# A change to a kernel

A Trainium2 kernel in raw Bass. Each change is traced through the code before it is run; then its result is given, and at the end why.

## The inputs

From the reference program:

~~~python
D_MODEL = 1024
BATCH = 1
SEQ = 256
DEPTH = 1
DEC_BATCH = 1
DEC_SEQ = 1024
PAST_LEN = 128
D_MIX = D_MODEL
POOL_WIDTH = D_MIX // 2
POOL_WINDOWS = (2, 4, 8, 16)
POOL_GROUP = POOL_WIDTH // len(POOL_WINDOWS)
MLSTM_WIDTH = D_MIX - POOL_WIDTH
MLSTM_HEADS = 4
MLSTM_HEAD_DIM = MLSTM_WIDTH // MLSTM_HEADS
CHUNK = 128
N_GATE_COLS = 4 * MLSTM_HEADS
OFF_POOL = 0
OFF_Q = OFF_POOL + POOL_WIDTH
OFF_K = OFF_Q + MLSTM_WIDTH
OFF_V = OFF_K + MLSTM_WIDTH
OFF_O = OFF_V + MLSTM_WIDTH
OFF_G = OFF_O + MLSTM_WIDTH
P_IN = OFF_G + N_GATE_COLS
N_GROUPS = 4
EXPERTS_PER_GROUP = 8
N_EXPERTS = N_GROUPS * EXPERTS_PER_GROUP
TOP_K_INNER = 2
D_EXPERT = D_MODEL // 2
MOE_BLOCK = 128
EPS = 1e-6
kernel_name = "hymba_pool_mlstm_hmoe_encoder"
_drawn_inputs = setup_inputs
def setup_inputs(seed: int = 0) -> dict:
    key = jax.random.key(seed)
    ks = jax.random.split(key, 20)
    f32 = jnp.float32
    nrm = lambda k, shape, s: jax.random.normal(k, shape, f32) * s
    H = MLSTM_HEADS
    i_bias = nrm(ks[6], (DEPTH, 2 * H), 0.1)
    f_bias = jnp.tile(jnp.linspace(3.0, 6.0, H, dtype=f32), 2)[None, :] + nrm(ks[7], (DEPTH, 2 * H), 0.1)
    return {
        "x_prompt": nrm(ks[0], (BATCH, SEQ, D_MODEL), 1.0),
        "x_sample": nrm(ks[1], (DEC_BATCH, DEC_SEQ, D_MODEL), 1.0),
        "norm1_g": 1.0 + nrm(ks[2], (DEPTH, D_MODEL), 0.05),
        "w_in": nrm(ks[3], (DEPTH, D_MODEL, P_IN), D_MODEL ** -0.5),
        "pool_w": nrm(ks[4], (DEPTH, len(POOL_WINDOWS), POOL_GROUP, POOL_GROUP), POOL_GROUP ** -0.5),
        "pool_scale": 1.0 + nrm(ks[5], (DEPTH, POOL_WIDTH), 0.1),
        "gate_b": jnp.concatenate([i_bias, f_bias], axis=-1),
        "head_norm_g": 1.0 + nrm(ks[8], (DEPTH, MLSTM_WIDTH), 0.05),
        "w_out": nrm(ks[9], (DEPTH, D_MIX, D_MODEL), D_MIX ** -0.5),
        "norm2_g": 1.0 + nrm(ks[10], (DEPTH, D_MODEL), 0.05),
        "router_group_w": nrm(ks[11], (DEPTH, D_MODEL, N_GROUPS), D_MODEL ** -0.5),
        "router_group_b": nrm(ks[12], (DEPTH, N_GROUPS), 0.01),
        "router_expert_w": nrm(ks[13], (DEPTH, D_MODEL, N_GROUPS, EXPERTS_PER_GROUP), D_MODEL ** -0.5),
        "router_expert_b": nrm(ks[14], (DEPTH, N_GROUPS, EXPERTS_PER_GROUP), 0.01),
        "expert_w_gate": nrm(ks[15], (DEPTH, N_EXPERTS, D_MODEL, D_EXPERT), D_MODEL ** -0.5),
        "expert_w_up": nrm(ks[16], (DEPTH, N_EXPERTS, D_MODEL, D_EXPERT), D_MODEL ** -0.5),
        "expert_w_down": nrm(ks[17], (DEPTH, N_EXPERTS, D_EXPERT, D_MODEL), D_EXPERT ** -0.5),
        "final_norm_g": 1.0 + nrm(ks[18], (D_MODEL,), 0.05),
    }
def setup_inputs(seed=0):
    import zlib
    import numpy as np
    out = dict(_drawn_inputs(seed))
    spreads = {}
    factors = {'router_group_b': 3.399, 'router_expert_b': 3.554}
    for name, (base, spread) in spreads.items():
        noise = np.random.default_rng([zlib.crc32(name.encode()), seed]).standard_normal(out[name].shape)
        drawn = base * np.exp(spread * noise) if base else spread * noise
        out[name] = __import__('jax').numpy.asarray(drawn.astype(out[name].dtype))
    for name, factor in factors.items():
        out[name] = (out[name] * factor).astype(out[name].dtype)
    return out
~~~

## The kernel

This version passes the check below. Parts that the changes do not touch are left out, as marked.

~~~python
from contextlib import ExitStack
import numpy as np
import concourse.bass as bass
from concourse import mybir
F32 = mybir.dt.float32
F32R = mybir.dt.float32r
BF16 = mybir.dt.bfloat16
I32 = mybir.dt.int32
ALU = mybir.AluOpType
ACT = mybir.ActivationFunctionType
AX = mybir.AxisListType
P = 128
KB = 1024
EPS = 1e-6
MASKED = -1e30
def build(nc, x_prompt, x_sample, norm1_g, w_in, pool_w, pool_scale, gate_b, head_norm_g, w_out,
          norm2_g, router_group_w, router_group_b, router_expert_w, router_expert_b,
          expert_w_gate, expert_w_up, expert_w_down, final_norm_g, y_prompt, y_sample):
    S0, D = x_prompt.shape[1:]
    S1 = x_sample.shape[1]
    T = S0 + S1
    NT = T // P
    C0 = S0 // P
    KD = D // P
    NG = pool_w.shape[1]
    WINDOWS = (2, 4, 8, 16)
    H = head_norm_g.shape[1] // P
    PW, MW = NG * P, H * P
    GR = router_group_w.shape[2]
    EPG = router_expert_w.shape[3]
    E = GR * EPG
    F = expert_w_gate.shape[3]
    KF = F // P
    NL = GR + E
    CAP = T
    SEGS = [(0, 512), (512, 512), (1024, 256)]
    assert (NT, KD, NG, H, KF, E) == (10, 8, 4, 4, 4, 32) and D == 1024
    xn2_dram = nc.dram_tensor("xn2_scratch", (T, D), F32).ap()
    y_dram = nc.dram_tensor("expert_rows", (2 * T + P, D), F32).ap()
    list_dram = nc.dram_tensor("row_lists", (E * CAP, 1), I32).ap()
    pooled_dram = nc.dram_tensor("pooledT", (PW, T), F32).ap()
    ogate_dram = nc.dram_tensor("ogateT", (MW, T), F32).ap()
    def tokens(t, a, b):
        return (a[0, t * P:(t + 1) * P, :] if t < C0 else b[0, (t - C0) * P:(t - C0 + 1) * P, :])
    base = (nc.sbuf_base + 63) // 64 * 64
    top = [base]
    def at(name, off, shape, dt):
        return nc.alloc_sbuf_tensor_at(name, shape, dt, offset=off)
    def const(name, shape, dt=F32):
        size = int(np.prod(shape[1:])) * (2 if dt == BF16 else 4)
        off = top[0]
        top[0] += (size + 31) // 32 * 32
        return at(name, off, shape, dt)
# ... lines 54 to 66 left out
    rbias = const("rbias", [P, NL])
# ... lines 68 to 79 left out
    rt = at("rt", top[0] - 4 * T, [P, 512], F32)
# ... lines 81 to 100 left out
    PADW = 8 + S0 + 8 + S1 + 8
# ... lines 102 to 114 left out
    END = V0 + 8 * KB
# ... lines 116 to 127 left out
    def cbuf(name, shape, dt=F32):
        off = c_off[0]
        c_off[0] += (int(np.prod(shape[1:])) * 4 + 31) // 32 * 32
        return at(name, off, shape, dt)
# ... lines 132 to 142 left out
    def mbuf(name, shape, dt=F32):
        off = m_off[0]
        m_off[0] += (int(np.prod(shape[1:])) * 4 + 31) // 32 * 32
        return at(name, off, shape, dt)
    NST, NRG = 12, 6
# ... lines 148 to 160 left out
    row_g = mbuf("row_g", [P, 2], I32)
# ... lines 162 to 164 left out
    NF = 6
# ... lines 166 to 168 left out
    psum = nc.alloc_psum_tensor("psum", [P, 8, 512], F32)
    def two(i):
        return psum[:, i:i + 2, :]
    ctx = ExitStack()
    with ctx:
        ctx.enter_context(nc.allow_non_contiguous_dma(reason="one word to a partition"))
        def sem(name):
            return ctx.enter_context(nc.semaphore(name))
# ... lines 177 to 191 left out
            sem(n) for n in ("kq_ready", "nm_ready", "uk_done", "wgt_done", "s_done", "kv_ready", "num_done", "state_done", "h_done"))
        wo_load = [sem(f"wo_load{i}") for i in range(2)]
        wohi_done, wolo_done = sem("wohi_done"), sem("wolo_done")
        c_in = [sem(f"c_in{i}") for i in range(2)]
        g2_in = sem("g2_in")
        xc_in = [sem(f"xc_in{i}") for i in range(2)]
        hsum_done, hss_done, hroot_done, hrecip_done, hn_done, hT_ready, mixf_done, mixhi_done, mixlo_done = (
            sem(n) for n in ("hsum_done", "hss_done", "hroot_done", "hrecip_done", "hn_done", "hT_ready", "mixf_done",
                             "mixhi_done", "mixlo_done"))
        out_ready, x1_done, x1root_done, xn2_done, xn2T_ready, xn2T_done, logits_ready = (
            sem(n) for n in ("out_ready", "x1_done", "x1root_done", "xn2_done", "xn2T_ready", "xn2T_done", "logits_ready"))
        xn2_out = [sem(f"xn2_out{i}") for i in range(2)]
        list_out = [sem(f"list_out{i}") for i in range(2)]
        chosen_done, rank_ready, slots_done, count_ready, rounds_done, wexp_done, wts_done = (
            sem(n) for n in ("chosen_done", "rank_ready", "slots_done", "count_ready", "rounds_done", "wexp_done",
                             "wts_done"))
        e_load = [sem(f"e_load{i}") for i in range(NST)]
        ehi_done, elo_done, piece_used, row_load, row_done, rows_copied, gx_load, ext_ready, exhi_done, exlo_done = (
            sem(n) for n in ("ehi_done", "elo_done", "piece_used", "row_load", "row_done", "rows_copied", "gx_load",
                             "ext_ready", "exhi_done", "exlo_done"))
        sg_done, h_ready, ht_ready, hthi_done, htlo_done, y_left, y_right, y_out, row_step = (
            sem(n) for n in ("sg_done", "h_ready", "ht_ready", "hthi_done", "htlo_done", "y_left", "y_right", "y_out",
                             "row_step"))
        f_in = [sem(f"f_in{i}") for i in range(NF)]
        f_out = [sem(f"f_out{i}") for i in range(3)]
        gf_in, f_sum, f_root, f_done = sem("gf_in"), sem("f_sum"), sem("f_root"), sem("f_done")
        pool_past = sem("pool_past")
        dve_step, act_step = sem("dve_step"), sem("act_step")
        block = ctx.enter_context(nc.Block())
        U, G, O, K, Q, VV = 0, NG, NG + 1, NG + 1 + H, NG + 1 + 2 * H, NG + 1 + 3 * H
        NSL = VV + H
        COL = {U: 0, Q: PW, K: PW + MW, VV: PW + 2 * MW, O: PW + 3 * MW}
        GATES = PW + 4 * MW
        N_EDGE = sum(w - 1 for w in WINDOWS)
        N_CONST = 20
# ... lines 227 to 232 left out
        NPROJ = len(proj)
        last_use = {m: n + 1 for n, (_, m, _) in enumerate(proj)}
        def act_results(n):
            return sum(kind in "ukq" for kind, _, _ in proj[:n])
        def bank_free(eng, n):
            if n < 4:
                return
            m = n - 4
            if m < NPROJ and proj[m][0] == "g":
                eng.wait_ge(gates_took, proj[m][2] + 1)
            elif m < NPROJ and proj[m][0] == "o":
                eng.wait_ge(ev_full, place["o", proj[m][1] - O, proj[m][2]] + 1)
            elif m < NPROJ:
                eng.wait_ge(act_took, act_results(m + 1))
            else:
                eng.wait_ge(v_took, m - NPROJ + 1)
# ... lines 249 to 255 left out
        def chunk_of(step, back):
            if not back:
                return step
            return C0 - 1 - step if step < C0 else NT - 1 - (step - C0)
        NU = 4 * NT
        def unit(n):
            step, pair, d = n // 4, n // 2 % 2, n % 2
            return step, pair, d, chunk_of(step, d)
        def complete_after(t):
            return 4 * (C0 if t < C0 else max(t, NT - 1 + C0 - t) + 1)
        order = sorted(range(NT), key=complete_after)
        EARLY = NT - 4
        def carries(step):
            return step not in (C0 - 1, NT - 1)
        def wait(eng, s, value):
            if not isinstance(value, int) or value >= 1:
                eng.wait_ge(s, value)
        def load_half_steps(eng):
            eng.wait_ge(rounds_done, 1)
            return eng.value_load(half_steps[0:1, 0:1], min_val=0, max_val=E // 2 * (NT - 1)) + E // 2
        def gu_piece(i, c):
            if isinstance(i, int) and i == 0:
                return c, c, c % NRG, 1
            return 12 * i - 4 + c, (8 + c) % NST, (2 + c) % NRG, i + c // 4
        def down_piece(i, c):
            return 12 * i + 4 + c, 4 + c, (4 + c) % NRG, i + 1
        def last_piece(i, c):
            return 12 * i + 8 + c, 8 + c, (2 + c) % NRG, i + 1
        @block.sync
        def _(sp):
# ... lines 286 to 339 left out
            def piece_in(piece, src, d2):
                number, slot, _, _ = piece
                wait(sp, elo_done, number - NST + 1)
                dst = e_st[:, slot, :, :]
                sp.dma_start(dst if d2 else dst.rearrange("p a n -> p (a n)"), src).then_inc(e_load[slot], 16)
            def gu_in(i, c):
                w = expert_w_up if c % 2 else expert_w_gate
                kk = 2 * (c // 2)
                piece_in(gu_piece(i, c), w[0, bass.ds(i % E, 1), :, :]
                         .rearrange("a (p k) n -> p (a k) n", k=KD)[:, kk:kk + 2, :], True)
            def down_in(piece, e, c):
                piece_in(piece, expert_w_down[0, bass.ds(e % E, 1), :, :]
                         .rearrange("a (p k) n -> p (a k) n", k=KF)[:, c, :], False)
            sp.wait_ge(hss_done, NT)
            for c in range(4):
                gu_in(0, c)
            sp.wait_ge(out_ready, NT)
            sp.wait_ge(x1root_done, NT)
            for c in range(4, 8):
                gu_in(0, c)
            n_half = load_half_steps(sp)
            def step(i):
                for c in range(8):
                    gu_in(i, c)
                for c in range(4):
                    down_in(down_piece(i, c), i - 1, c)
            step(1)
            with sp.Fori(1, n_half) as j:
                step(2 * j)
                step(2 * j + 1)
            last = 2 * n_half - 1
            for c in range(4):
                down_in(last_piece(last, c), last, c)
            sp.wait_ge(y_out, 32 * n_half)
            sp.dma_start(gf_b[:, :], final_norm_g.rearrange("(a d) -> a d", a=1).broadcast_to([P, D])).then_inc(gf_in, 16)
            for t in range(NT):
                if t >= NF:
# ... lines 377 to 386 left out
        def _(pool):
            def x_in_tile(t):
                if t >= 3:
                    pool.wait_ge(xn_done, t - 2)
                pool.dma_start(x_in[:, t % 3, :], tokens(t, x_prompt, x_sample)).then_inc(x_load[t % 3], 16)
# ... lines 392 to 429 left out
            pool.iota(ramp_i[:, 0:EPG], pattern=[[-1, EPG]], base=EPG, channel_multiplier=0).then_inc(pool_step, 1)
            pool.iota(ramp_i[:, EPG:EPG + E], pattern=[[CAP, E]], base=0, channel_multiplier=0).then_inc(pool_step, 1)
            pool.wait_ge(pool_step, 9)
            pool.tensor_copy(ramp[:, :], ramp_i[:, 0:EPG]).then_inc(consts_done, 1)
            pool.tensor_copy(ebase[:, :], ramp_i[:, EPG:EPG + E]).then_inc(consts_done, 1)
            pool.dma_start(list_dram.rearrange("(q n) a -> q (n a)", q=80), sentinel[:, :]).then_inc(list_set, 16)
            for i, (kind, c, s) in enumerate(ring):
                a, n = SEGS[s]
# ... lines 438 to 441 left out
            for t in order:
                pool.wait_ge(h_done, complete_after(t))
                pool.tensor_tensor(h_fb[:, 0, t, :], h_fb[:, 0, t, :], h_fb[:, 1, t, :], ALU.add).then_inc(hsum_done, 1)
            def entries_out(i):
                pool.wait_ge(slots_done, i + 1)
                for k in range(2):
                    pool.indirect_dma_start(
                        out=list_dram, out_offset=bass.IndirectOffsetOnAxis(ap=slot_i[:, i, k:k + 1], axis=0),
                        in_=rowval[:, k, order[i]:order[i] + 1], in_offset=None).then_inc(list_out[i % 2], 16)
            for i, t in enumerate(order):
                pool.wait_ge(xn2_done, i + 1)
                pool.dma_start(xn2_dram[t * P:(t + 1) * P, :], xn2[:, i % 2, :]).then_inc(xn2_out[i % 2], 16)
                if i >= 3:
                    entries_out(i - 3)
            for i in range(NT - 3, NT):
                entries_out(i)
            for i in range(2):
                pool.wait_ge(list_out[i], 16 * NT)
                pool.wait_ge(xn2_out[i], 16 * (NT // 2))
            def rows_in(i, b):
                wait(pool, rows_copied, i - 1)
                wait(pool, ext_ready, i - 1)
                pool.sem_inc(pool_past, 1)
                pool.dma_start(row_raw[:, b:b + 1],
                               list_dram[bass.ds((i % E) * CAP + (i // E) * P, P), :]).then_inc(row_load, 16)
                pool.wait_ge(row_done, i + 1)
                pool.sem_inc(pool_past, 1)
                pool.indirect_dma_start(
                    out=gx[:, b, :], out_offset=None, in_=xn2_dram,
                    in_offset=bass.IndirectOffsetOnAxis(ap=row_g[:, b:b + 1], axis=0)).then_inc(gx_load, 16)
            def rows_out(i, b):
                pool.wait_ge(y_left, i + 1)
                pool.wait_ge(y_right, i + 1)
                pool.sem_inc(pool_past, 1)
                pool.indirect_dma_start(
                    out=y_dram, out_offset=bass.IndirectOffsetOnAxis(ap=row_s[:, b:b + 1], axis=0),
                    in_=yo[:, b, :], in_offset=None).then_inc(y_out, 16)
                pool.wait_ge(y_out, 16 * (i + 1))
            rows_in(0, 0)
            rows_in(1, 1)
            rows_in(2, 0)
            n_half = load_half_steps(pool)
            with pool.Fori(1, n_half) as j:
                rows_in(2 * j + 1, 1)
                rows_out(2 * j - 2, 0)
                rows_in(2 * j + 2, 0)
                rows_out(2 * j - 1, 1)
            rows_out(2 * n_half - 2, 0)
            rows_out(2 * n_half - 1, 1)
        @block.tensor
        def _(pe):
            def product3(out, a, b, start, stop):
                (a_hi, a_lo), (b_hi, b_lo) = a, b
                pe.matmul(out, a_hi, b_hi, start=start, stop=False)
                pe.matmul(out, a_hi, b_lo, start=False, stop=False)
                return pe.matmul(out, a_lo, b_hi, start=False, stop=stop)
            def x_transposes(t):
                pe.wait_ge(xn_done, t + 1)
                if t >= 2:
                    pe.wait_ge(xlo_done, t - 1)
                for k in range(KD):
                    last = pe.transpose(psum[:, 4 + 2 * (t % 2) + k // 4, (k % 4) * P:(k % 4 + 1) * P],
                                        xn[:, t % 2, k:D:KD], ident[:, :])
                last.then_inc(xt_ready, 1)
# ... lines 506 to 607 left out
            def h_transposes(i):
                pe.wait_ge(hn_done, i + 1)
                if i >= 1:
                    pe.wait_ge(mixf_done, i)
                for k in range(H):
                    last = pe.transpose(psum[:, 4, k * P:(k + 1) * P], h_fb[:, 0, order[i], k * P:(k + 1) * P],
                                        ident[:, :])
                last.then_inc(hT_ready, 1)
            def out_rows(t, half):
                if half == 0:
                    pe.wait_ge(mixlo_done, t + 1)
                    if t >= 2:
                        pe.wait_ge(x1_done, t - 1)
                for k in range(KD):
                    c = slice(half * 512, (half + 1) * 512)
                    last = product3(psum[:, 2 * (t % 2) + half, :], (mix_hi[:, t % 2, k, :], mix_lo[:, t % 2, k, :]),
                                    (wo_hi[:, k, c], wo_lo[:, k, c]), k == 0, k == KD - 1)
                if half == 1:
                    last.then_inc(out_ready, 1)
            def xn2_transposes(t):
                pe.wait_ge(xn2_done, t + 1)
                if t >= 1:
                    pe.wait_ge(xn2T_done, t)
                for k in range(KD):
                    last = pe.transpose(psum[:, 5 + k // 4, (k % 4) * P:(k % 4 + 1) * P], xn2[:, t % 2, k:D:KD],
                                        ident[:, :])
                last.then_inc(xn2T_ready, 1)
            def router(t):
                pe.wait_ge(xn2T_done, t + 1)
                if t >= 1:
                    pe.wait_ge(slots_done, t)
                for k in range(KD):
                    last = pe.matmul(psum[:, 7, 0:NL], xn2T[:, k, :], rw[:, k, :], start=(k == 0), stop=(k == KD - 1))
                last.then_inc(logits_ready, 1)
            def ranks(t):
                pe.wait_ge(chosen_done, t + 1)
                for t2 in range(t):
                    pe.matmul(psum[:, 7, 64:64 + E], onesb[:, :], chosen[:, t2, :], start=(t2 == 0), stop=False)
                pe.matmul(psum[:, 7, 64:64 + E], laterb[:, :], chosen[:, t, :], start=(t == 0),
                          stop=True).then_inc(rank_ready, 1)
            pe.wait_ge(wolo_done, KD)
            pe.wait_ge(num_done, NU)
            pe.wait_ge(consts_done, N_CONST)
            h_transposes(0)
            h_transposes(1)
            for t in range(NT + 3):
                if 0 <= t - 3 < NT:
                    ranks(t - 3)
                if t < NT:
                    out_rows(t, 0)
                if 0 <= t - 2 < NT:
                    router(t - 2)
                if t + 2 < NT:
                    h_transposes(t + 2)
                if t < NT:
                    out_rows(t, 1)
                if 0 <= t - 1 < NT:
                    xn2_transposes(t - 1)
            pe.wait_ge(slots_done, NT)
            for t in range(NT):
                last = pe.matmul(psum[:, 7, 128:128 + E], onesb[:, :], chosen[:, t, :], start=(t == 0), stop=(t == NT - 1))
            last.then_inc(count_ready, 1)
            def ex_transposes(i, b):
                pe.wait_ge(gx_load, 16 * (i + 1))
                wait(pe, exlo_done, i)
                for k in range(KD):
                    last = pe.transpose(psum[:, 2 + k // 4, (k % 4) * P:(k % 4 + 1) * P], gx[:, b, k:D:KD], ident[:, :])
                last.then_inc(ext_ready, 1)
            def gate_up(i, b):
                pe.wait_ge(exlo_done, i + 1)
                wait(pe, h_ready, i)
                for c in range(8):
                    number, _, r, _ = gu_piece(i, c)
                    pe.wait_ge(elo_done, number + 1)
                    for kk in range(2):
                        k = 2 * (c // 2) + kk
                        last = product3(psum[:, c % 2, :], (ex_hi[:, b, k, :], ex_lo[:, b, k, :]),
                                        (e_hi[:, r, kk, :], e_lo[:, r, kk, :]), k == 0, k == KD - 1)
                    last.then_inc(piece_used, 1)
            def down(piece, i):
                pe.wait_ge(htlo_done, i + 1)
                wait(pe, y_left, i)
                wait(pe, y_right, i)
                for c in range(4):
                    number, _, r, _ = piece(c)
                    pe.wait_ge(elo_done, number + 1)
                    for half in range(2):
                        last = product3(psum[:, 4 + half, :], (ht_hi[:, c, :], ht_lo[:, c, :]),
                                        (e_hi[:, r, half, :], e_lo[:, r, half, :]), c == 0, c == 3)
                    last.then_inc(piece_used, 1)
            def h_turn(i):
                pe.wait_ge(h_ready, i + 1)
                for k in range(KF):
                    last = pe.transpose(psum[:, 6, k * P:(k + 1) * P], hh[:, k:F:KF], ident[:, :])
                last.then_inc(ht_ready, 1)
            def step(i, b):
                gate_up(i, b)
                ex_transposes(i + 1, 1 - b)
                down(lambda c: down_piece(i, c), i - 1)
                h_turn(i)
# ... lines 708 to 719 left out
        def _(act):
            steps = [0]
            def link(ins):
                steps[0] += 1
                ins.then_inc(act_step, 1)
                act.wait_ge(act_step, steps[0])
            def w_part(m):
                act.wait_ge(w_load[m % 2], 16 * (m // 2 + 1 + (3 if m >= G and m % 2 == G % 2 else 0)))
                if m >= 4:
                    act.wait_ge(proj_ready, last_use[m - 4])
                act.activation(w_hi[:, m % 4, :, :], w_st[:, m % 2, :, :], ACT.Copy).then_inc(whi_done, 1)
            def x_part(t):
                act.wait_ge(xt_ready, t + 1)
                b = 4 + 2 * (t % 2)
                for half in range(2):
                    ins = act.activation(xT_hi[:, 4 * half:4 * half + 4, t * P:(t + 1) * P],
                                         psum[:, b + half, :].rearrange("p (k n) -> p k n", k=4), ACT.Copy)
                ins.then_inc(xhi_done, 1)
            def ring_slot(i):
                if i >= 4:
                    act.wait_ge(ev_out[i % 4], 16 * (i // 4))
# ... lines 741 to 816 left out
            def head_squares(i):
                t = order[i]
                act.wait_ge(hsum_done, i + 1)
                for h in range(H):
                    ins = act.activation(h_fb[:, 1, t, h * P:(h + 1) * P], h_fb[:, 0, t, h * P:(h + 1) * P],
                                         ACT.Square, accum_out=hstat[:, 0, i, h:h + 1])
                ins.then_inc(hss_done, 1)
# ... lines 824 to 850 left out
            def head_roots(first, stop):
                act.wait_ge(hss_done, stop)
                act.activation(hstat[:, 1, first:stop, :], hstat[:, 0, first:stop, :], ACT.Sqrt, bias=epsc[:, :],
                               scale=1.0 / P).then_inc(hroot_done, 1)
            def norm_heads(i):
                if i in (0, squared):
                    act.wait_ge(hrecip_done, 1 if i == 0 else 2)
                t = order[i]
                for h in range(H):
                    ins = act.activation(h_fb[:, 0, t, h * P:(h + 1) * P], h_fb[:, 0, t, h * P:(h + 1) * P], ACT.Copy,
                                         scale=hstat[:, 1, i, h:h + 1])
                ins.then_inc(hn_done, 1)
            def mix_hi_part(i):
                act.wait_ge(mixf_done, i + 1)
                if i >= 2:
                    act.wait_ge(out_ready, i - 1)
                act.activation(mix_hi[:, i % 2, :, :], mixf[:, i % 2, :, :], ACT.Copy).then_inc(mixhi_done, 1)
            def second_root(i):
                act.wait_ge(x1_done, i + 1)
                if i >= 1:
                    act.wait_ge(x1root_done, i)
                link(act.activation(sq_c[:, :], x1[:, order[i], :], ACT.Square, accum_out=stat[:, 2, i:i + 1]))
                act.activation(stat[:, 3, i:i + 1], stat[:, 2, i:i + 1], ACT.Sqrt, bias=epsc[:, :],
                               scale=1.0 / D).then_inc(x1root_done, 1)
            def xn2T_part(i):
                act.wait_ge(xn2T_ready, i + 1)
                if i >= 1:
                    act.wait_ge(logits_ready, i)
                for half in range(2):
                    ins = act.activation(xn2T[:, 4 * half:4 * half + 4, :],
                                         psum[:, 5 + half, :].rearrange("p (k n) -> p k n", k=4), ACT.Copy)
                ins.then_inc(xn2T_done, 1)
# ... lines 883 to 904 left out
            def hi_part(piece):
                number, slot, r, loads = piece
                act.wait_ge(e_load[slot], 16 * loads)
                wait(act, piece_used, number - NRG + 1)
                act.activation(e_hi[:, r, :, :], e_st[:, slot, :, :], ACT.Copy).then_inc(ehi_done, 1)
            def ex_hi_part(i, b):
                act.wait_ge(ext_ready, i + 1)
                for half in range(2):
                    ins = act.activation(ex_hi[:, b, 4 * half:4 * half + 4, :],
                                         psum[:, 2 + half, :].rearrange("p (k n) -> p k n", k=4), ACT.Copy)
                ins.then_inc(exhi_done, 1)
            def ht_hi_part(i):
                act.wait_ge(ht_ready, i + 1)
                act.activation(ht_hi[:, :, :], psum[:, 6, :].rearrange("p (k n) -> p k n", k=KF),
                               ACT.Copy).then_inc(hthi_done, 1)
            def y_half(i, b, whole):
                act.wait_ge(piece_used, whole)
                act.activation(yo[:, b, 0:512], psum[:, 4, :], ACT.Copy).then_inc(y_left, 1)
            def silu(i):
                act.wait_ge(piece_used, gu_piece(i, 7)[0] + 1)
                wait(act, h_ready, i)
                act.activation(sg[:, :], psum[:, 0, :], ACT.Silu).then_inc(sg_done, 1)
            def step(i, b):
                for c in range(2):
                    hi_part(gu_piece(i, c))
                ht_hi_part(i - 1)
                hi_part(gu_piece(i, 2))
                if not isinstance(i, int) or i >= 2:
                    y_half(i - 2, b, down_piece(i - 1, 3)[0] + 1)
                for c in range(3, 8):
                    hi_part(gu_piece(i, c))
                for c in range(2):
                    hi_part(down_piece(i, c))
                silu(i)
                ex_hi_part(i + 1, 1 - b)
                for c in range(2, 4):
                    hi_part(down_piece(i, c))
# ... lines 942 to 968 left out
        def _(dve):
            steps = [0]
            def link(ins):
                steps[0] += 1
                ins.then_inc(dve_step, 1)
                dve.wait_ge(dve_step, steps[0])
            def w_part(m):
                dve.wait_ge(whi_done, m + 1)
                dve.tensor_tensor(w_lo[:, m % 4, :, :], w_st[:, m % 2, :, :], w_hi[:, m % 4, :, :].bitcast(F32),
                                  ALU.subtract).then_inc(wlo_done, 1)
                if m == G - 2:
                    dve.wait_ge(wlo_done, m + 1)
                    dve.memset(w_st[:, G % 2, :, :], 0.0).then_inc(gate_slot_zero, 1)
            def x_part(t):
                dve.wait_ge(xhi_done, t + 1)
                b = 4 + 2 * (t % 2)
                for half in range(2):
                    k = slice(4 * half, 4 * half + 4)
                    ins = dve.tensor_tensor(xT_lo[:, k, t * P:(t + 1) * P],
                                            psum[:, b + half, :].rearrange("p (k n) -> p k n", k=4),
                                            xT_hi[:, k, t * P:(t + 1) * P].bitcast(F32), ALU.subtract)
                ins.then_inc(xlo_done, 1)
# ... lines 991 to 1029 left out
            def by_direction(fn):
                fn(slice(0, 32), slice(0, T), slice(0, T))
                ins = None
                for a, b in ((0, S0), (S0, T)):
                    rev = slice(b - 1, a - 1 if a else None, -1)
                    ins = fn(slice(32, 64), slice(a, b), rev)
                return ins
            def turn(dst, src):
                return by_direction(lambda r, o, i: dve.tensor_copy(dst[r, o], src[r, i]))
            def ends(x):
                return x[:, :].rearrange("p (c n) -> p c n", n=P)[:, :, P - 1]
            def starts(x):
                return x[:, :].rearrange("p (c n) -> p c n", n=P)[:, :, 0]
            def per_chunk(x):
                return x[:, :].unsqueeze(2).broadcast_to([64, NT, P])
            def chunked(x):
                return x[:, :].rearrange("p (c n) -> p c n", n=P)
            def gates_in(s, n):
                a, length = SEGS[s]
                dve.wait_ge(proj_ready, n + 1)
                if s == 0:
                    dve.wait_ge(consts_in, 16 * 11)
                dve.tensor_scalar(g_i[:, a:a + length], psum[0:64, n % 4, 0:length], gbias[:, 0:1], None, ALU.add)
                dve.tensor_scalar(g_f[:, a:a + length], psum[64:P, n % 4, 0:length], gbias[:, 1:2], None,
                                  ALU.add).then_inc(gates_took, 1)
# ... lines 1055 to 1107 left out
            def pair_of(x):
                return x[:, 0:2 * (P + 1)].rearrange("p (h n) -> p h n", h=2)
            def weighted(n):
                step, pair, d, ck = unit(n)
                dve.wait_ge(wgt_done, n + 1)
                if n >= 2:
                    dve.wait_ge(kv_ready, n - 1)
                dve.tensor_tensor(sT[:, d, :, :], psum[:, 4 * d, 2 * P:4 * P].rearrange("p (h n) -> p h n", h=2),
                                  wgt[:, d, :, :], ALU.mult).then_inc(s_done, 1)
            def heads_out(n):
# ... lines 1118 to 1128 left out
                ins.then_inc(state_done, 1)
                wait(dve, h_done, n - 1)
                link(dve.tensor_tensor(tq[:, d, :, :], pair_of(psum[:, 4 * d + 3, :]),
                                       cols[:, ck, 1, r:r + 2].unsqueeze(2).broadcast_to([P, 2, P + 1]), ALU.mult))
                dve.tensor_tensor(tq[:, d, :, :], tq[:, d, :, :], pair_of(psum[:, 4 * d + 2, :]), ALU.add).then_inc(num_done, 1)
                dve.wait_ge(num_done, n + 1)
                link(dve.tensor_tensor(dn[:, d, :], tq[:, d, :, P], cols[:, ck, 2, r:r + 2], ALU.max))
# ... lines 1136 to 1152 left out
            def mix(i):
                b = i % 2
                dve.wait_ge(c_in[b], 32 * (i // 2 + 1))
                dve.wait_ge(hT_ready, i + 1)
                for k in range(H):
                    ins = dve.scalar_tensor_tensor(out=mixf[:, b, NG + k, :], in0=psum[:, 4, k * P:(k + 1) * P],
                                                   scalar=hgain[:, k:k + 1], in1=og[:, b, k, :],
                                                   op0=ALU.mult, op1=ALU.mult)
                ins.then_inc(mixf_done, 1)
            def mix_lo_part(i):
                b = i % 2
                dve.wait_ge(mixhi_done, i + 1)
                dve.tensor_tensor(mix_lo[:, b, :, :], mixf[:, b, :, :], mix_hi[:, b, :, :].bitcast(F32),
                                  ALU.subtract).then_inc(mixlo_done, 1)
            def residual(i):
                b, t = i % 2, order[i]
                dve.wait_ge(out_ready, i + 1)
                dve.wait_ge(xc_in[b], 16 * (i // 2 + 1))
                x1_t = x1[:, t, :].rearrange("p (a n) -> p a n", a=2)
                dve.tensor_tensor(x1_t, x1_t, two(2 * b), ALU.add).then_inc(x1_done, 1)
            def second_norm(i):
                b, t = i % 2, order[i]
                dve.wait_ge(x1root_done, i + 1)
                link(dve.reciprocal(stat[:, 3, i:i + 1], stat[:, 3, i:i + 1]))
                if i >= 2:
                    dve.wait_ge(xn2_out[b], 16 * (i // 2))
                    dve.wait_ge(xn2T_ready, i - 1)
                if i == 0:
                    dve.wait_ge(g2_in, 16)
                dve.scalar_tensor_tensor(out=xn2[:, b, :], in0=x1[:, t, :], scalar=stat[:, 3, i:i + 1],
                                         in1=g2_b[:, :], op0=ALU.mult, op1=ALU.mult).then_inc(xn2_done, 1)
            lg, el = rt[:, 16:16 + GR], rt[:, 16 + GR:16 + NL]
            gtop, gr, etop, er, etop2 = (rt[:, 52 + i:53 + i] for i in range(5))
# ... lines 1186 to 1189 left out
            def first_max(values, n, top, key, one_hot):
                link(dve.tensor_reduce(top, values, AX.X, ALU.max))
                link(dve.scalar_tensor_tensor(out=eq[:, 0:n], in0=values, scalar=top, in1=ramp[:, EPG - n:EPG],
                                              op0=ALU.is_ge, op1=ALU.mult))
                link(dve.tensor_reduce(key, eq[:, 0:n], AX.X, ALU.max))
                link(dve.tensor_scalar(one_hot, ramp[:, EPG - n:EPG], key, None, ALU.is_equal))
            def route(t):
                dve.wait_ge(logits_ready, t + 1)
                wait(dve, chosen_done, t)
                link(dve.tensor_tensor(rt[:, 16:16 + NL], psum[:, 7, 0:NL], rbias[:, :], ALU.add))
                first_max(lg, GR, gtop, gr, oh_g)
                dve.tensor_scalar(rgs[:, order[t], :], lg, gtop, None, ALU.subtract)
                by_group = emask.rearrange("p (g e) -> p g e", g=GR)
                link(dve.tensor_tensor(by_group, el.rearrange("p (g e) -> p g e", g=GR),
                                       oh_g.unsqueeze(2).broadcast_to([P, GR, EPG]), ALU.mult))
                link(dve.tensor_reduce(esel, emask.rearrange("p (g e) -> p e g", g=GR), AX.X, ALU.add))
                first_max(esel, EPG, etop, er, oh_e[:, 0:EPG])
                link(dve.scalar_tensor_tensor(out=esel2, in0=oh_e[:, 0:EPG], scalar=MASKED, in1=esel,
                                              op0=ALU.mult, op1=ALU.add))
                first_max(esel2, EPG, etop2, er, oh_e[:, EPG:2 * EPG])
                dve.tensor_tensor(rd21[:, order[t]:order[t] + 1], etop2, etop, ALU.subtract)
                for k in range(2):
                    ins = dve.tensor_tensor(both[:, k * E:(k + 1) * E].rearrange("p (g e) -> p g e", g=GR),
                                            oh_g.unsqueeze(2).broadcast_to([P, GR, EPG]),
                                            oh_e[:, k * EPG:(k + 1) * EPG].unsqueeze(1).broadcast_to([P, GR, EPG]),
                                            ALU.mult)
                link(ins)
                dve.tensor_tensor(chosen[:, t, :], both[:, 0:E], both[:, E:2 * E], ALU.add).then_inc(chosen_done, 1)
            def list_rows(t):
                dve.wait_ge(rank_ready, t + 1)
                wait(dve, slots_done, t)
                link(dve.tensor_tensor(rank, psum[:, 7, 64:64 + E], ebase[:, :], ALU.add))
                link(dve.tensor_tensor(prod.rearrange("p (k e) -> p k e", k=2), both.rearrange("p (k e) -> p k e", k=2),
                                       rank.unsqueeze(1).broadcast_to([P, 2, E]), ALU.mult))
                link(dve.tensor_reduce(slot_f, prod.rearrange("p (k e) -> p k e", k=2), AX.X, ALU.add))
                dve.tensor_copy(slot_i[:, t, :], slot_f).then_inc(slots_done, 1)
            def head_reciprocal(part, first, stop):
                dve.wait_ge(hroot_done, part)
                dve.reciprocal(hstat[:, 1, first:stop, :], hstat[:, 1, first:stop, :]).then_inc(hrecip_done, 1)
# ... lines 1229 to 1258 left out
            link(dve.tensor_tensor(wts[:, 1, :], wts[:, 0, :], rd21[:, :], ALU.mult))
            def lo_part(piece):
                number, slot, r, _ = piece
                dve.wait_ge(ehi_done, number + 1)
                dve.tensor_tensor(e_lo[:, r, :, :], e_st[:, slot, :, :], e_hi[:, r, :, :].bitcast(F32),
                                  ALU.subtract).then_inc(elo_done, 1)
            def ex_lo_part(i, b):
                dve.wait_ge(exhi_done, i + 1)
                for half in range(2):
                    k = slice(4 * half, 4 * half + 4)
                    ins = dve.tensor_tensor(ex_lo[:, b, k, :], psum[:, 2 + half, :].rearrange("p (k n) -> p k n", k=4),
                                            ex_hi[:, b, k, :].bitcast(F32), ALU.subtract)
                ins.then_inc(exlo_done, 1)
            def ht_lo_part(i):
                dve.wait_ge(hthi_done, i + 1)
                dve.tensor_tensor(ht_lo[:, :, :], psum[:, 6, :].rearrange("p (k n) -> p k n", k=KF),
                                  ht_hi[:, :, :].bitcast(F32), ALU.subtract).then_inc(htlo_done, 1)
            def source_rows(i, b):
                dve.wait_ge(row_load, 16 * (i + 1))
                wait(dve, gx_load, 16 * (i - 1))
                wait(dve, row_done, i)
                dve.tensor_copy(row_f[:, 0:1], row_raw[:, b:b + 1]).then_inc(row_step, 1)
                dve.wait_ge(row_step, 3 * i + 1)
                dve.tensor_scalar(row_f[:, 1:2], row_f[:, 0:1], float(T), float(T), ALU.is_ge, ALU.mult).then_inc(row_step, 1)
                dve.wait_ge(row_step, 3 * i + 2)
                dve.tensor_tensor(row_f[:, 2:3], row_f[:, 0:1], row_f[:, 1:2], ALU.subtract).then_inc(row_step, 1)
                dve.wait_ge(row_step, 3 * i + 3)
                dve.tensor_scalar(row_g[:, b:b + 1], row_f[:, 2:3], float(T - 1), None, ALU.min).then_inc(row_done, 1)
            def keep_rows(i, b):
                wait(dve, y_out, 16 * (i - 1))
                dve.tensor_copy(row_s[:, b:b + 1], row_raw[:, b:b + 1]).then_inc(rows_copied, 1)
            def y_half(i, b, whole):
                dve.wait_ge(piece_used, whole)
                dve.tensor_copy(yo[:, b, 512:1024], psum[:, 5, :]).then_inc(y_right, 1)
            def hidden(i):
                dve.wait_ge(sg_done, i + 1)
                wait(dve, ht_ready, i)
                dve.tensor_tensor(hh[:, :], psum[:, 1, :], sg[:, :], ALU.mult).then_inc(h_ready, 1)
            def step(i, b):
                for c in range(2):
                    lo_part(gu_piece(i, c))
                ht_lo_part(i - 1)
                source_rows(i + 1, 1 - b)
                lo_part(gu_piece(i, 2))
                if not isinstance(i, int) or i >= 2:
                    y_half(i - 2, b, down_piece(i - 1, 3)[0] + 1)
                for c in range(3, 8):
                    lo_part(gu_piece(i, c))
                for c in range(2):
                    lo_part(down_piece(i, c))
                hidden(i)
                ex_lo_part(i + 1, 1 - b)
                for c in range(2, 4):
                    lo_part(down_piece(i, c))
                keep_rows(i, b)
            for c in range(4):
                lo_part(gu_piece(0, c))
            source_rows(0, 0)
            ex_lo_part(0, 0)
            source_rows(1, 1)
            for c in range(4, 8):
                lo_part(gu_piece(0, c))
            hidden(0)
            ex_lo_part(1, 1)
            keep_rows(0, 0)
            step(1, 1)
            n_half = load_half_steps(dve)
            with dve.Fori(1, n_half) as j:
                step(2 * j, 0)
# ... lines 1328 to 1334 left out
            def final_sum(t):
                b = t % NF
                dve.wait_ge(f_in[b], 32 * (t // NF + 1))
                link(dve.scalar_tensor_tensor(out=x1[:, t, :], in0=f_y[:, b, 0, :], scalar=wts[:, 0, t:t + 1],
                                              in1=x1[:, t, :], op0=ALU.mult, op1=ALU.add))
                dve.scalar_tensor_tensor(out=x1[:, t, :], in0=f_y[:, b, 1, :], scalar=wts[:, 1, t:t + 1],
                                         in1=x1[:, t, :], op0=ALU.mult, op1=ALU.add).then_inc(f_sum, 1)
            def final_norm(t):
                dve.wait_ge(f_root, t + 1)
                link(dve.reciprocal(wts[:, 3, t:t + 1], wts[:, 3, t:t + 1]))
                if t == 0:
                    dve.wait_ge(gf_in, 16)
                if t >= 3:
                    dve.wait_ge(f_out[t % 3], 16 * (t // 3))
                dve.scalar_tensor_tensor(out=f_o[:, t % 3, :], in0=x1[:, t, :], scalar=wts[:, 3, t:t + 1],
                                         in1=gf_b[:, :], op0=ALU.mult, op1=ALU.mult).then_inc(f_done, 1)
# ... lines 1351 to 1355 left out
_INS = ["x_prompt", "x_sample", "norm1_g", "w_in", "pool_w", "pool_scale", "gate_b", "head_norm_g", "w_out",
        "norm2_g", "router_group_w", "router_group_b", "router_expert_w", "router_expert_b",
        "expert_w_gate", "expert_w_up", "expert_w_down", "final_norm_g"]
def kernel(**inputs):
# ... lines 1360 to 1365 left out
    for name in _INS:
        a = _np.ascontiguousarray(inputs[name])
        arrays[f"in_{name}_dram"] = a
        args.append(nc.dram_tensor(f"in_{name}_dram", a.shape, _mybir.dt.from_np(a.dtype), kind="ExternalInput").ap())
    for i, name in enumerate(("x_prompt", "x_sample")):
        args.append(nc.dram_tensor(f"out_{i}_dram", inputs[name].shape, _mybir.dt.float32, kind="ExternalOutput").ap())
# ... lines 1372 to 1375 left out
~~~

## The check

Each version is built for the chip and then run in the instruction-level simulator with its race detector on. The run must end, and the outputs must be finite and agree with the reference within bounds. A version can fail by a data race, a semaphore race, a deadlock, NaN or inf, wrong values, a read of memory that it has not written, or a refusal by the build. The simulator fills memory that was never written with NaN and refuses most reads of bytes that still belong to an earlier tile. The race detector takes semaphore waits and drains, with what follows from them, as order. Queue order serves between TensorE's matmuls and transposes, except in the row-tile case below; on another engine it does not order a compute instruction's write after an earlier compute instruction's read, whatever the distance. It also counts as data races, when nothing orders them, two engines on one PSUM bank and 32-partition quadrant, reads included; two matmuls from different row tiles of one tiling mode into one bank and quadrant; and two Pool instructions in which different Q7 cores both read or both write the same 16 partitions, the cores being counted from each operand's start partition. A wait on an engine's compute instruction covers its earlier compute instructions. Most reads of SBUF or PSUM bytes last written under another tensor's name are refused, padding included.

## Change 1, to the kernel above

~~~diff
--- before.py
+++ after.py
@@ -198,16 +198,19 @@
         hsum_done, hss_done, hroot_done, hrecip_done, hn_done, hT_ready, mixf_done, mixhi_done, mixlo_done = (
             sem(n) for n in ("hsum_done", "hss_done", "hroot_done", "hrecip_done", "hn_done", "hT_ready", "mixf_done",
                              "mixhi_done", "mixlo_done"))
-        out_ready, x1_done, x1root_done, xn2_done, xn2T_ready, xn2T_done, logits_ready = (
-            sem(n) for n in ("out_ready", "x1_done", "x1root_done", "xn2_done", "xn2T_ready", "xn2T_done", "logits_ready"))
+        out_ready, x1_done, x1root_done, xn2_done, xn2T_ready, xn2T_done, logits_ready, logits_taken = (
+            sem(n) for n in ("out_ready", "x1_done", "x1root_done", "xn2_done", "xn2T_ready", "xn2T_done", "logits_ready",
+                             "logits_taken"))
         xn2_out = [sem(f"xn2_out{i}") for i in range(2)]
         list_out = [sem(f"list_out{i}") for i in range(2)]
         chosen_done, rank_ready, slots_done, count_ready, rounds_done, wexp_done, wts_done = (
             sem(n) for n in ("chosen_done", "rank_ready", "slots_done", "count_ready", "rounds_done", "wexp_done",
                              "wts_done"))
         e_load = [sem(f"e_load{i}") for i in range(NST)]
-        ehi_done, elo_done, piece_used, row_load, row_done, rows_copied, gx_load, ext_ready, exhi_done, exlo_done = (
-            sem(n) for n in ("ehi_done", "elo_done", "piece_used", "row_load", "row_done", "rows_copied", "gx_load",
+        row_load = [sem(f"row_load{i}") for i in range(2)]
+        gx_load = [sem(f"gx_load{i}") for i in range(2)]
+        ehi_done, elo_done, piece_used, row_done, rows_copied, ext_ready, exhi_done, exlo_done = (
+            sem(n) for n in ("ehi_done", "elo_done", "piece_used", "row_done", "rows_copied",
                              "ext_ready", "exhi_done", "exlo_done"))
         sg_done, h_ready, ht_ready, hthi_done, htlo_done, y_left, y_right, y_out, row_step = (
             sem(n) for n in ("sg_done", "h_ready", "ht_ready", "hthi_done", "htlo_done", "y_left", "y_right", "y_out",
@@ -270,6 +273,8 @@
         def wait(eng, s, value):
             if not isinstance(value, int) or value >= 1:
                 eng.wait_ge(s, value)
+        def slot_loads(i, b):
+            return 8 * i + 16 - 8 * b
         def load_half_steps(eng):
             eng.wait_ge(rounds_done, 1)
             return eng.value_load(half_steps[0:1, 0:1], min_val=0, max_val=E // 2 * (NT - 1)) + E // 2
@@ -357,13 +362,13 @@
             sp.wait_ge(x1root_done, NT)
             for c in range(4, 8):
                 gu_in(0, c)
-            n_half = load_half_steps(sp)
             def step(i):
                 for c in range(8):
                     gu_in(i, c)
                 for c in range(4):
                     down_in(down_piece(i, c), i - 1, c)
             step(1)
+            n_half = load_half_steps(sp)
             with sp.Fori(1, n_half) as j:
                 step(2 * j)
                 step(2 * j + 1)
@@ -458,17 +463,18 @@
             for i in range(2):
                 pool.wait_ge(list_out[i], 16 * NT)
                 pool.wait_ge(xn2_out[i], 16 * (NT // 2))
-            def rows_in(i, b):
+            def list_in(i, b):
                 wait(pool, rows_copied, i - 1)
                 wait(pool, ext_ready, i - 1)
                 pool.sem_inc(pool_past, 1)
                 pool.dma_start(row_raw[:, b:b + 1],
-                               list_dram[bass.ds((i % E) * CAP + (i // E) * P, P), :]).then_inc(row_load, 16)
+                               list_dram[bass.ds((i % E) * CAP + (i // E) * P, P), :]).then_inc(row_load[b], 16)
+            def rows_in(i, b):
                 pool.wait_ge(row_done, i + 1)
                 pool.sem_inc(pool_past, 1)
                 pool.indirect_dma_start(
                     out=gx[:, b, :], out_offset=None, in_=xn2_dram,
-                    in_offset=bass.IndirectOffsetOnAxis(ap=row_g[:, b:b + 1], axis=0)).then_inc(gx_load, 16)
+                    in_offset=bass.IndirectOffsetOnAxis(ap=row_g[:, b:b + 1], axis=0)).then_inc(gx_load[b], 16)
             def rows_out(i, b):
                 pool.wait_ge(y_left, i + 1)
                 pool.wait_ge(y_right, i + 1)
@@ -477,13 +483,18 @@
                     out=y_dram, out_offset=bass.IndirectOffsetOnAxis(ap=row_s[:, b:b + 1], axis=0),
                     in_=yo[:, b, :], in_offset=None).then_inc(y_out, 16)
                 pool.wait_ge(y_out, 16 * (i + 1))
+            list_in(0, 0)
+            list_in(1, 1)
             rows_in(0, 0)
             rows_in(1, 1)
+            list_in(2, 0)
             rows_in(2, 0)
             n_half = load_half_steps(pool)
             with pool.Fori(1, n_half) as j:
+                list_in(2 * j + 1, 1)
                 rows_in(2 * j + 1, 1)
                 rows_out(2 * j - 2, 0)
+                list_in(2 * j + 2, 0)
                 rows_in(2 * j + 2, 0)
                 rows_out(2 * j - 1, 1)
             rows_out(2 * n_half - 2, 0)
@@ -632,10 +643,12 @@
                     last = pe.transpose(psum[:, 5 + k // 4, (k % 4) * P:(k % 4 + 1) * P], xn2[:, t % 2, k:D:KD],
                                         ident[:, :])
                 last.then_inc(xn2T_ready, 1)
-            def router(t):
+            def router(t, ranks_read):
                 pe.wait_ge(xn2T_done, t + 1)
                 if t >= 1:
-                    pe.wait_ge(slots_done, t)
+                    pe.wait_ge(logits_taken, t)
+                if ranks_read:
+                    pe.wait_ge(slots_done, ranks_read)
                 for k in range(KD):
                     last = pe.matmul(psum[:, 7, 0:NL], xn2T[:, k, :], rw[:, k, :], start=(k == 0), stop=(k == KD - 1))
                 last.then_inc(logits_ready, 1)
@@ -651,12 +664,15 @@
             h_transposes(0)
             h_transposes(1)
             for t in range(NT + 3):
-                if 0 <= t - 3 < NT:
+                if 0 <= t - 3 < NT and t != NT + 1:
                     ranks(t - 3)
                 if t < NT:
                     out_rows(t, 0)
-                if 0 <= t - 2 < NT:
-                    router(t - 2)
+                if t == NT + 1:
+                    router(t - 2, t - 3)
+                    ranks(t - 3)
+                elif 0 <= t - 2 < NT:
+                    router(t - 2, t - 2)
                 if t + 2 < NT:
                     h_transposes(t + 2)
                 if t < NT:
@@ -668,7 +684,7 @@
                 last = pe.matmul(psum[:, 7, 128:128 + E], onesb[:, :], chosen[:, t, :], start=(t == 0), stop=(t == NT - 1))
             last.then_inc(count_ready, 1)
             def ex_transposes(i, b):
-                pe.wait_ge(gx_load, 16 * (i + 1))
+                pe.wait_ge(gx_load[b], slot_loads(i, b))
                 wait(pe, exlo_done, i)
                 for k in range(KD):
                     last = pe.transpose(psum[:, 2 + k // 4, (k % 4) * P:(k % 4 + 1) * P], gx[:, b, k:D:KD], ident[:, :])
@@ -1196,7 +1212,8 @@
             def route(t):
                 dve.wait_ge(logits_ready, t + 1)
                 wait(dve, chosen_done, t)
-                link(dve.tensor_tensor(rt[:, 16:16 + NL], psum[:, 7, 0:NL], rbias[:, :], ALU.add))
+                dve.tensor_tensor(rt[:, 16:16 + NL], psum[:, 7, 0:NL], rbias[:, :], ALU.add).then_inc(logits_taken, 1)
+                dve.wait_ge(logits_taken, t + 1)
                 first_max(lg, GR, gtop, gr, oh_g)
                 dve.tensor_scalar(rgs[:, order[t], :], lg, gtop, None, ALU.subtract)
                 by_group = emask.rearrange("p (g e) -> p g e", g=GR)
@@ -1274,8 +1291,7 @@
                 dve.tensor_tensor(ht_lo[:, :, :], psum[:, 6, :].rearrange("p (k n) -> p k n", k=KF),
                                   ht_hi[:, :, :].bitcast(F32), ALU.subtract).then_inc(htlo_done, 1)
             def source_rows(i, b):
-                dve.wait_ge(row_load, 16 * (i + 1))
-                wait(dve, gx_load, 16 * (i - 1))
+                dve.wait_ge(row_load[b], slot_loads(i, b))
                 wait(dve, row_done, i)
                 dve.tensor_copy(row_f[:, 0:1], row_raw[:, b:b + 1]).then_inc(row_step, 1)
                 dve.wait_ge(row_step, 3 * i + 1)
@@ -1311,11 +1327,13 @@
                 for c in range(2, 4):
                     lo_part(down_piece(i, c))
                 keep_rows(i, b)
-            for c in range(4):
+            for c in range(2):
                 lo_part(gu_piece(0, c))
             source_rows(0, 0)
+            source_rows(1, 1)
+            for c in range(2, 4):
+                lo_part(gu_piece(0, c))
             ex_lo_part(0, 0)
-            source_rows(1, 1)
             for c in range(4, 8):
                 lo_part(gu_piece(0, c))
             hidden(0)
~~~

### Trace

1. The hunks, in order.
 - Semaphores: `logits_taken` is new. `row_load` and `gx_load` become lists of two.
 - `slot_loads(i, b)` gives `8*i + 16 - 8*b`.
 - SP: `load_half_steps(sp)` moves below `step(1)`, which touches `e_st` slots 8-11, 0-3 and 4-7.
 - Pool: `rows_in` is split into `list_in` (`row_raw`) and `rows_in` (`gx`). The prologue becomes list 0, list 1, rows 0, rows 1, list 2, rows 2.
 - PE: `router` takes `ranks_read` and waits on `logits_taken`. At t = NT+1 = 11, `ranks(8)` goes behind `router(9)`, in bank 7. `ex_transposes` waits on `gx_load[b]`.
 - DVE `route`: the `link` becomes an increment of, and a wait on, `logits_taken`.
 - DVE `source_rows`: it waits on `row_load[b]`, and the `gx_load` wait goes.
 - DVE prologue: both `source_rows` calls run after `lo_part` 0 and 1.

2. Does `slot_loads` count correctly? For i=0, b=0 it gives 16, and for i=1, b=1 it gives 16. For i=2, b=0 it gives 32, and for i=3, b=1 it gives 32. For i=20 it gives 176 = 16*11, and slot 0 has then had loads 0, 2, ..., 20, which is 11. In the loop, i = 2j+1 with b=1 gives 16j+16, which is j+1 loads. The printed calls alternate b with i, so the counts match.

3. Can a later DMA fill the count of an earlier one? Load i+2 on `row_load[b]` needs `rows_copied >= i+1`, so `keep_rows(i)` has run, and it follows `source_rows(i)` on DVE. Gather i+2 on `gx_load[b]` follows `list_in(i+2)` on Pool, which waited `ext_ready >= i+1`, so PE had already passed its wait for gather i. Each semaphore has one DMA in flight. The Trainium skill's DMA page asks for one semaphore per in-flight slot, and this form meets that.

4. The removed `wait(dve, gx_load, 16 * (i - 1))` protected `row_g[:, b]` from being overwritten while gather i-2 reads it. What orders it now? `source_rows(2, 0)` waits `row_load[0] >= 32`. That DMA is issued after `ext_ready >= 1`, which `ex_transposes(0)` signals after `gx_load[0] >= 16`, the completion of gather 0. For i=3, `ext_ready >= 2` comes after `gx_load[1] >= 16`. A middle trip, i=20, needs `ext_ready >= 19`, transposes 0 to 18, hence gather 18. The order is transitive. For i=0 and 1 there was no wait before, and there is no earlier gather.

5. The `row_raw` and `gx` slots. `list_in(2, 0)` writes column 0 after `rows_copied >= 1`, so after `source_rows(0)` and `keep_rows(0)` have read it. `rows_in(2, 0)` writes `gx[:, 0]` behind the same Pool waits, `ext_ready >= 1` among them. `list_in(1, 1)` goes out before `row_done` is 1, but it writes another column, and the `list_out` waits above it cover `list_dram`.

6. `row_f` is single. `source_rows(1, 1)` follows `source_rows(0, 0)` directly. Its first write comes after `wait(row_done, 1)`, which covers the reads of item 0. Its `row_step` waits are 4, 5 and 6, and item 0 made 3 increments. This is ordered.

7. Deadlock in the prologue? Pool issues lists 0 and 1 with no wait on the MoE stage. DVE makes `row_done` 1 and 2 after `lo_part` of pieces 0 and 1, which depend on ACT and the SP loads. Gathers 0 and 1 follow. PE transposes item 0, and DVE reaches `lo_part` 2 and 3, then `ex_lo_part(0, 0)`. Pieces 2 and 3 need no `piece_used`, as NRG is 6. Pieces 6 and 7 need the first matmul pieces, which need `exlo_done` 1, signalled before DVE reaches them. `list_in(2, 0)` needs `keep_rows(0)`, which comes before `step(1, 1)`. In the loop Pool keeps its former order of list, rows, out. No cycle appears.

8. Gather 1 formerly came after `ex_lo_part(0)`. Does the earlier start expose memory? Pool has waited for all 10 `list_out` pairs, so all `slots_done`, and for all `xn2_out`. These follow the last router, transposes and out rows. DVE work before `source_rows` is covered by `row_done`, and earlier ACT work by `ehi_done` ahead of `lo_part(0)`. Nothing printed is left uncovered.

9. Bank 7, ordinary trips. `router(0, 0)` has no bank wait. `router(5, 5)` waits `logits_taken >= 5` and `slots_done >= 5`. The second is the old wait, so the guard is at least as strong.

10. Bank 7 at t=11. `router(9, 8)` waits `xn2T_done >= 10`, `logits_taken >= 9` and `slots_done >= 8`. DVE has then finished reading logits 8 and ranks 7. After that read `route(8)` works in SBUF. `ranks(8)` then waits `chosen_done >= 9`. `list_rows(8)` reads after `rank_ready >= 9`, behind both groups. At t=12 `ranks(9)` waits `chosen_done >= 10`, so `route(9)` has read its logits. As `both` is single, `list_rows(8)` has to precede `route(9)`; the call loop is not printed.

11. Does the start flag of `ranks(8)` harm logits 9? The Trainium skill's PSUM page says a first matmul clears written bits over the bank, not data. Logits occupy columns 0-35 and ranks 64-95. The router group has already stopped, and no later matmul adds to it. The data stays.

12. Does `ranks(8)` now wait on something that needs it? The new requirement is `xn2T_done` 10. ACT needs `xn2T_ready` 10 and `logits_ready` 9, both issued by PE at t=10. `xn2_done` 10 was already needed by `xn2_transposes(9)` ahead of the old `ranks(8)`. Only ACT's unprinted order could add a cycle, and no printed line suggests one.

13. `route`: `dve.wait_ge(logits_taken, t + 1)` keeps the read-after-write of `rt`. `link` counts in Python, so dropping one call shifts the later values consistently.

14. SP: what did the moved wait guard? `step(1)` starts with numbers 8-11 in slots 8-11, whose wait value is 8-12+1 = -3 up to 0, so it is skipped. These loads used to follow `rounds_done >= 1`. Now they follow `out_ready >= NT` and `x1root_done >= NT` only. `xn2`, `xn2T` and the routing scratch are still live then. If slots 8-11 share bytes with them, this is a race. The address of `e_st` is in an omitted line. Slots 4-7 already load under the same two waits. The next piece, number 12 into slot 0, waits `elo_done >= 1`, which comes after the rounds work on DVE. The exposure is 16 KiB per partition, and the printed lines show no overlap. `half_steps` is still loaded before SP's Fori, and DVE already loads it after its own `step(1, 1)`.

15. Weighing. The semaphore split, the dropped gather wait and the bank 7 reordering all close by printed waits. The riskiest new access is the early load of `e_st` slots 8-11. Only `sp.wait_ge(out_ready, NT)` and `sp.wait_ge(x1root_done, NT)` stand before it, and the placement is not shown. Should it fail, a data race with the last `xn2` or routing buffers would come first. The forecast is a pass, with that reservation.

Verdict before the run: it passes the check (chance of passing: 72 in 100).

### Result

The version passed the check.

## Why change 1 passed

A near version failed with a semaphore race:

~~~text
SemaphoreRace: DVE (I-7837) waits for semaphore $203 row_load >= 16, which can be met by Pool (I-832) (incremented it to 16) and also by Pool (I-834) (incremented it to 32): on hardware the wait may pass after either.
~~~

From that version to this one:

~~~diff
--- before.py
+++ after.py
@@ -208,6 +208,8 @@
                              "wts_done"))
         e_load = [sem(f"e_load{i}") for i in range(NST)]
-        ehi_done, elo_done, piece_used, row_load, row_done, rows_copied, gx_load, ext_ready, exhi_done, exlo_done = (
-            sem(n) for n in ("ehi_done", "elo_done", "piece_used", "row_load", "row_done", "rows_copied", "gx_load",
+        row_load = [sem(f"row_load{i}") for i in range(2)]
+        gx_load = [sem(f"gx_load{i}") for i in range(2)]
+        ehi_done, elo_done, piece_used, row_done, rows_copied, ext_ready, exhi_done, exlo_done = (
+            sem(n) for n in ("ehi_done", "elo_done", "piece_used", "row_done", "rows_copied",
                              "ext_ready", "exhi_done", "exlo_done"))
         sg_done, h_ready, ht_ready, hthi_done, htlo_done, y_left, y_right, y_out, row_step = (
@@ -272,4 +274,6 @@
             if not isinstance(value, int) or value >= 1:
                 eng.wait_ge(s, value)
+        def slot_loads(i, b):
+            return 8 * i + 16 - 8 * b
         def load_half_steps(eng):
             eng.wait_ge(rounds_done, 1)
@@ -465,5 +469,5 @@
                 pool.sem_inc(pool_past, 1)
                 pool.dma_start(row_raw[:, b:b + 1],
-                               list_dram[bass.ds((i % E) * CAP + (i // E) * P, P), :]).then_inc(row_load, 16)
+                               list_dram[bass.ds((i % E) * CAP + (i // E) * P, P), :]).then_inc(row_load[b], 16)
             def rows_in(i, b):
                 pool.wait_ge(row_done, i + 1)
@@ -471,5 +475,5 @@
                 pool.indirect_dma_start(
                     out=gx[:, b, :], out_offset=None, in_=xn2_dram,
-                    in_offset=bass.IndirectOffsetOnAxis(ap=row_g[:, b:b + 1], axis=0)).then_inc(gx_load, 16)
+                    in_offset=bass.IndirectOffsetOnAxis(ap=row_g[:, b:b + 1], axis=0)).then_inc(gx_load[b], 16)
             def rows_out(i, b):
                 pool.wait_ge(y_left, i + 1)
@@ -681,5 +685,5 @@
             last.then_inc(count_ready, 1)
             def ex_transposes(i, b):
-                pe.wait_ge(gx_load, 16 * (i + 1))
+                pe.wait_ge(gx_load[b], slot_loads(i, b))
                 wait(pe, exlo_done, i)
                 for k in range(KD):
@@ -1288,6 +1292,5 @@
                                   ht_hi[:, :, :].bitcast(F32), ALU.subtract).then_inc(htlo_done, 1)
             def source_rows(i, b):
-                dve.wait_ge(row_load, 16 * (i + 1))
-                wait(dve, gx_load, 16 * (i - 1))
+                dve.wait_ge(row_load[b], slot_loads(i, b))
                 wait(dve, row_done, i)
                 dve.tensor_copy(row_f[:, 0:1], row_raw[:, b:b + 1]).then_inc(row_step, 1)
~~~

The riskiest place is the new pair `list_in(0, 0)`, `list_in(1, 1)`: two list loads are issued with no wait on the MoE stage between them. The line that keeps this right is `.then_inc(row_load[b], 16)`, paired with `dve.wait_ge(row_load[b], slot_loads(i, b))`. Items 0 and 1 each wait for 16, but on different semaphores.

The near version increments one `row_load` for both. Its `source_rows(0, 0)` waits for 16*(0+1) = 16. The message says this wait can be met by Pool I-832 (to 16) and by Pool I-834 (to 32). The Trainium skill's DMA page gives the same rule: partial completions of two DMAs that share a semaphore can fill one count, so each in-flight slot needs its own. On a chip, `row_raw` could then be read stale.

In the kernel before the change, `rows_in(0, 0)` held `pool.wait_ge(row_done, i + 1)` before the next list load, so one load was in flight.

Within a slot, reuse is ordered by `rows_copied >= i-1` and `ext_ready >= i-1`. Gathers 0 and 1 can now also overlap. Formerly `ex_lo_part(0, 0)` stood ahead of `source_rows(1, 1)`. A shared `gx_load` would likely have raced too; the message does not name it.

The trace in hindsight. The forecast was right. Steps 2 and 3 decided it: 8*0+16-0 = 16, 8*1+16-8 = 16, 8*2+16-0 = 32, with one DMA in flight per semaphore. Step 4 also holds: `list_in(2, 0)` waits for `ext_ready` 1, which follows gather 0, so the dropped `gx_load` wait is covered. Steps 10, 12 and 14 rested partly on left-out lines: the DVE call loop, ACT's order and the address of `e_st`. The pass settles these doubts for the simulator's run: no race over slots 8-11 (4 slots of 4 KiB, 16 KiB) and no cycle at t=11. It shows nothing about the chip. A near version with a shared `gx_load` alone is not run.

To carry over. When a change issues two DMAs back to back that a consumer's handshake used to separate, check that each has its own completion semaphore or that every wait on a shared one counts both, recount the per-slot wait values, and find the wait that bars a third load from the same slot.
